# A change to a kernel

A Trainium2 kernel in raw Bass. Each change is traced through the code before it is run; then its result is given, and at the end why.

## The inputs

From the reference program:

~~~python
D_MODEL = 1024
BATCH = 1
SEQ = 512
DEPTH = 2
PLE_DIM = 256
HEAD_DIM = 64
SB_WIDTH = D_MODEL // 4
SB_HEADS = SB_WIDTH // HEAD_DIM
MLA_WIDTH = D_MODEL // 2
MLA_HEADS = MLA_WIDTH // HEAD_DIM
MLA_NOPE_DIM = 64
MLA_ROPE_DIM = 32
MLA_V_DIM = HEAD_DIM
MLA_Q_RANK = 384
MLA_KV_RANK = 256
CONV_WIDTH = D_MODEL // 4
CONV_K = 3
MIX_WIDTH = SB_WIDTH + MLA_WIDTH + CONV_WIDTH
IN_SIZES = (SB_WIDTH, SB_WIDTH, SB_WIDTH,
            MLA_Q_RANK, MLA_KV_RANK, MLA_ROPE_DIM,
            CONV_WIDTH, CONV_WIDTH, CONV_WIDTH)
IN_WIDTH = sum(IN_SIZES)
D_FF = 2816
Q_BLOCK = 128
ROPE_BASE = 10000.0
EPS = 1e-6
NEG_INF = -1e30
N_HEADS_A = 12
N_KV_A = 4
IDX_HEADS = 8
IDX_DIM = 64
IDX_ROPE_DIM = 32
TOPK_MAX = 256
DIL_PATTERNS = ((128, 1), (512, 4), (2048, 16))
HEADS_PER_DIL = 4
N_MEM_HEADS = 4
MEM_TOKENS = 256
D_FF_2 = ((8 * D_MODEL // 3 + 255) // 256) * 256
BLK = 128
ROPE_THETA = 10000.0
NEG = -1e30
A_IN = sum(A_SIZES)
B_IN = sum(B_SIZES)
def setup_inputs(seed=0):
    out = dict(first_inputs(seed))
    for name, value in second_inputs(seed + 1).items():
        if name != "x":
            out[name + "_2"] = value
    return out
def setup_inputs(seed=0):
    import zlib
    import numpy as np
    out = dict(_drawn_inputs(seed))
    spreads = {}
    factors = {'g_mla_q': 6.565,
     'g_mla_kv': 4.512,
     'g_ple_pre': 3.488,
     'l0_norm_mix_2': 7.922,
     'l0_norm_mem_2': 8.0,
     'l0_norm_ffn_2': 7.766,
     'l1_norm_mix_2': 8.0,
     'l1_norm_mem_2': 22.373,
     'l1_norm_ffn_2': 21.551}
    for name, (base, spread) in spreads.items():
        noise = np.random.default_rng([zlib.crc32(name.encode()), seed]).standard_normal(out[name].shape)
        drawn = base * np.exp(spread * noise) if base else spread * noise
        out[name] = __import__('jax').numpy.asarray(drawn.astype(out[name].dtype))
    for name, factor in factors.items():
        out[name] = (out[name] * factor).astype(out[name].dtype)
    return out
~~~

## The kernel

This version passes the check below. Parts that the changes do not touch are left out, as marked.

~~~python
from contextlib import ExitStack, contextmanager
import numpy as np
import concourse.bass as bass
from concourse import mybir
P = 128
D, S, DEPTH = 1024, 512, 2
KD = D // P
QB = S // P
PLE = 256
HD = 64
FF = 2816
KF = FF // P
# ... lines 13 to 40 left out
C_ID, C_TRI, C_ONEN, C_PMLA, C_PFULL, C_PIDX = range(0, 6 * P, P)
NC_F = 6 * P
M_STRICT, M_BAND, M_CAUSAL, M_DIL16 = 0, P, 2 * P, 3 * P
NM = 4 * P
# ... lines 45 to 70 left out
    def now(self, s):
        return self._value(s) + self.credit.get(s.name, 0)
# ... lines 73 to 86 left out
def program(nc, A, trips):
    ctx = ExitStack()
    at = [-(-nc.sbuf_base // 32) * 32]
    def region(n):
        o = at[0]
        at[0] += n
        assert at[0] <= nc.sbuf_usable_end, at[0]
# ... lines 94 to 103 left out
    slot_at = [region(8 * KB) for _ in range(RING)]
# ... lines 105 to 115 left out
    cf = sb("cf", [P, NC_F])
    mb = sb("mb", [P, NM], BF16)
    identb = sb("identb", [P, P], BF16)
# ... lines 119 to 146 left out
    VMEM = {"dsa": sb("VMEMa", [P, MB, 4 * HD], offset=ar + 80 * KB), "dil": sb("VMEMb", [P, MB, 4 * HD], offset=ar + 48 * KB)}
# ... lines 148 to 154 left out
    OH = {"dsa": sb("OHa", [P, KD, S], F32R, offset=ar + 56 * KB), "dil": sb("OHb", [P, KD // 2, S], F32R, offset=ar + 56 * KB), "mla": HH}
    OL = {"dsa": sb("OLa", [P, KD, S], F32R, offset=ar + 16 * KB), "dil": sb("OLb", [P, KD // 2, S], F32R, offset=ar + 64 * KB), "mla": HL}
    for kind in ("dsa", "dil"):
# ... lines 158 to 165 left out
    PRT = {"mla": sb("PRTa", [P, 4 * S], offset=SQo)}
    PRT["dsa"] = PRT["dil"] = PRT["mem_dsa"] = PRT["mem_dil"] = sb("PRTb", [P, 8 * S], offset=HHo)
# ... lines 168 to 175 left out
    PA, PB, PC, PD = (ctx.enter_context(nc.psum_tensor(f"ps{x}", [P, 2, S], F32)) for x in "ABCD")
    MS_Y, MS_X = PD[:, 0], PD[:, 1]
    credit = {}
    def sem(name, start=0):
        credit[name] = start
        return ctx.enter_context(nc.semaphore(name))
# ... lines 182 to 201 left out
    yb_ready = sem("yb_ready")
# ... lines 203 to 225 left out
    ident, tri, onen = cf[:, C_ID:C_ID + P], cf[:, C_TRI:C_TRI + P], cf[:, C_ONEN:C_ONEN + P]
# ... lines 227 to 232 left out
    def mla_rows():
        for c in range(MH // 2):
            for b in range(QB):
                for half in range(2):
                    h, n, cols = 2 * c + half, (b + 1) * P, slice(b * P, (b + 1) * P)
                    r, t = slice(64 * half, 64 * half + 64), slice(32 * (h % 4), 32 * (h % 4) + 32)
                    yield h, None, [(QM[r, c, cols], PROJ[r, c, 0:n], None, 0, 0, n),
                                    (QM[t, 4 + h // 4, cols], PROJ[t, C_KR, 0:n], mb[:, M_CAUSAL:M_CAUSAL + P], b * P, 0, n)], \
                        [VTM[:, j, h * HD:(h + 1) * HD] for j in range(b + 1)], cols
    def dsa_rows():
        for c in range(6):
            for b in range(QB):
                for half in range(2):
                    r = slice(64 * half, 64 * half + 64)
                    kv = 2 * (c // 3) + half
                    n = (b + 1) * P
                    yield 2 * c + half, PROJ[r, c, b * P:(b + 1) * P], \
                        [(PROJ[r, 6 + c // 3, 0:n], SEL[b][:, :], 0, 0, n)], \
                        [VT[:, 0, j, kv * HD:(kv + 1) * HD] for j in range(b + 1)], slice(b * P, (b + 1) * P)
    DIL_PAIRS = [(c, b) for c in range(2) for b in range(QB)]
    dil_bank = lambda j, x: (PA, PB)[j % 2][:, x]
    dil_first = lambda b: 0 if b > 0 else P
    dil_stat = lambda c, b, x: (2 * c + x) * QB + b
    dil_part = lambda b, g: slice(dil_first(b), 2 * P) if g == 0 else slice(2 * P, S)
    def dil_probs(j, x):
        i = 2 * j + x
        return (PR, PR2)[i // 8][:, i % 8 * S:(i % 8 + 1) * S]
    def dil_turns(j):
        b = DIL_PAIRS[j][1]
        return [(x, k) for x in range(2) for k in range(0 if b > 0 else 1, 4)]
    def dil_values(c, b, x, k):
        hc = slice((2 * c + x) * HD, (2 * c + x + 1) * HD)
        return (VT[:, 0, b - 1 + k, hc], slice(b * P, (b + 1) * P)) if k < 2 else (VT[:, k - 1, b, hc], slice(b, S, QB))
    dil_turned_at = lambda j, i: (j % 4 * 8 + i) * P
    dil_turn_bank = lambda t: (PC, PA)[t % 4 // 2][:, t % 2]
    def mem_rows(first_q, values):
        for c in range(2):
            for b in range(QB):
                for h in (2 * c, 2 * c + 1):
                    r = slice(64 * (h % 2), 64 * (h % 2) + 64)
                    yield h, PROJ[r, first_q + h // 2, b * P:(b + 1) * P], \
                        [(KVM[r, h // 2, :], None, 0, 0, MEM)], \
                        [values[:, j, h * HD:(h + 1) * HD] for j in range(MB)], slice(b * P, (b + 1) * P)
    CHUNKS = {"dsa": [10, 11, 12, 13, 14, 15] + list(range(10)) + [16, 17], "dil": list(range(IN_DIL))}
    QUERIES = {"dsa": [0, 1, 2, 3, 4, 5, 16, 17], "dil": [0, 1, 6, 7, 12, 13, 18, 19]}
    INDEX, MEMORY_ROUNDS = 8, 10
    index_weight_bank = PB[:, 0]
    logit_bank = lambda i: (PB, PC)[i % 4 // 2][:, i % 2]
    MASKED = MS_X[:, 0:P]
    MEMORY_AT = (8, 9, 12, 13)
    LOGITS = [(b, h) for b in range(1, QB) for h in range(IDXH)]
    RAN = {"mla": lambda: list(mla_rows()), "dsa": lambda: list(dsa_rows()),
           "mem_dsa": lambda: list(mem_rows(16, VMEM["dsa"])), "mem_dil": lambda: list(mem_rows(18, VMEM["dil"]))}
# ... lines 286 to 291 stand in the diff
        if which == "mem_dil":
            return PRM[:, i % 8 * MEM:(i % 8 + 1) * MEM]
        return PR[:, i % 8 * S:(i % 8 + 1) * S]
    def turned_slots(which):
        return PRT[which].shape[-1] // (2 * S)
    def turned(which, pair, block):
        at = pair % turned_slots(which) * 2 * S + block * P
        return PRT[which][:, at:at + P]
    def pair_blocks(pair):
        return len(pair[0][3]) + len(pair[1][3])
    def row_width(row):
        return max(seg[-2] + seg[-1] for seg in row[2])
    def groups(blocks):
        return [(g, min(4, blocks - g)) for g in range(0, blocks, 4)]
    def pairs_of(which):
        rows = RAN[which]()
        return [rows[i:i + 2] for i in range(0, len(rows), 2)]
    def rope_list(which):
        if which == "key":
            return [(PROJ[:, C_KR], P, tabM, C_PMLA)]
        if which == "idx":
            return [(PROJ[:, c], P, tabI, C_PIDX) for c in (14, 10, 11, 12, 13)]
        if which == "dsa":
            return [(PROJ[:, c], P, tabF, C_PFULL) for c in range(8)]
        return [(PROJ[:, 6 * g + c], P, tabF, C_PFULL) for g in range(3) for c in range(4)]
    def v_list(which):
        if which == "sb":
            return [([PROJ[:, C_SV + c, b * P:(b + 1) * P] for b in range(QB)], VT[:, 0, :, c * P:(c + 1) * P]) for c in range(2)]
        if which == "mla":
            return [([PROJ[:, C_SV + c, b * P:(b + 1) * P] for b in range(QB)], VTM[:, :, c * P:(c + 1) * P]) for c in range(4)]
        if which == "dsa":
            return [([PROJ[:, 8 + c, b * P:(b + 1) * P] for b in range(QB)], VT[:, 0, :, c * P:(c + 1) * P]) for c in range(2)]
        if which in ("mem_dsa", "mem_dil"):
            return [([KVM[:, 2 + c, b * P:(b + 1) * P] for b in range(MB)], VMEM[which[4:]][:, :, c * P:(c + 1) * P]) for c in range(2)]
        out = [([PROJ[:, 4 + c, b * P:(b + 1) * P] for b in range(QB)], VT[:, 0, :, c * P:(c + 1) * P]) for c in range(2)]
        for g in (1, 2):
            out += [([PROJ[:, 6 * g + 4 + c, b::QB] for b in range(QB)], VT[:, g, :, c * P:(c + 1) * P]) for c in range(2)]
        return out
    em_bank = lambda m: (PA if m < 2 else PB)[:, m % 2]
    ple_bank = lambda g: (PC, PA, PB, PC)[g // 2][:, g % 2]
    gate_bank = lambda m: (PA[:, 0], PA[:, 1], PC[:, 0])[m % 3]
    up_bank = lambda m: (PB[:, 0], PB[:, 1], PC[:, 1])[m % 3]
    mix_bank = lambda p: (PB, PC)[p // 2][:, p % 2] if p < 4 else PA[:, p % 2]
    gate_square = lambda m: YSS[:] if m == 0 else SQ[:, 1] if m == KD - 1 else MS_X
    SB_PAIRS = [(c, b) for c in range(2) for b in reversed(range(QB))]
# ... lines 337 to 339 left out
    sb_bank = lambda i: (PB, PA)[i // 2 % 2][:, i % 2, 0:sb_w(SB_UNITS[i][1])]
# ... lines 341 to 345 left out
    def _(sp):
# ... lines 347 to 352 left out
        def ring(pieces, lag=RING):
            nonlocal turn
            for _ in range(pieces):
# ... lines 356 to 360 left out
        def border():
# ... lines 362 to 365 left out
        def ffn():
            border()
# ... lines 368 to 370 left out
        with n.loop(DEPTH):
            ffn()
            border()
# ... lines 374 to 377 left out
            border()
        border()
# ... lines 380 to 382 left out
        for k in range(KD):
            sp.wait_ge(yb_ready, DEPTH * KD + k + 1)
# ... lines 385 to 387 left out
    def _(pool):
# ... lines 389 to 398 left out
        def ring(pieces, tiles=TILES):
            nonlocal turn
            for _ in range(pieces):
# ... lines 402 to 406 left out
        def border():
# ... lines 408 to 416 left out
        def ffn():
            border()
# ... lines 419 to 424 left out
            down()
        with n.loop(DEPTH):
            ffn()
            border()
            rounds(12)
            rounds(MH, KQ + KKV)
            rounds(KD)
            ffn()
            ring(RING)
            split(RING, TILES)
            split(RING + 1, TILES)
            n.full(hl_ready, KD)
            ring(RING)
        border()
        rounds(12)
        pool.wait_ge(ch_ready, n.now(ch_ready) + DEPTH * (KQ + KKV) + KD)
        for half in (slice(0, 4), slice(4, 8)):
            pool.tensor_tensor(NL[:, half], NRAW[:, half], NH[:, half], ALU.subtract).then_inc(cl_ready, 4)
        rounds(4 + KD)
        plain_ffn()
        n.full(hl_ready, KD)
        rounds(IN_DIL + 4 + KD // 2)
        plain_ffn()
    @block.tensor
    def _(pe):
        n = Counts(pe, credit, trips)
        pe.sem_inc(piece_used, AHEAD)
        taken = 0
        def next_slot():
            nonlocal taken
            taken += 1
            return (taken - 1) % RING
        def piece(slot, out, hi, lo, tiles, start=True, stop=True, cols=(0, P), first_tile=0, done=piece_used):
            for t in range(tiles):
                w = slice((first_tile + t) * P + cols[0], (first_tile + t) * P + cols[1])
                pe.matmul(out, WH[slot][:, w], hi[:, t], start=start and t == 0, stop=False)
                pe.matmul(out, WL[slot][:, w], hi[:, t], start=False, stop=False)
                mm = pe.matmul(out, WH[slot][:, w], lo[:, t], start=False, stop=stop and t == tiles - 1)
            if done is not None:
                mm.then_inc(done, 1)
        def chunk_high(slot, out, k):
            w = slice(k * P, (k + 1) * P)
            pe.matmul(out, WH[slot][:, w], HH[:, k], start=k == 0, stop=False)
            pe.matmul(out, WL[slot][:, w], HH[:, k], start=False, stop=False)
        def chunk_low(slot, out, k):
# ... lines 470 to 477 stand in the diff
                for slot, out in four[2:]:
                    chunk_high(slot, out, k)
                    chunk_low(slot, out, k)
            pe.wait_ge(w_split, n.full(w_split, 2))
            for k in range(KD):
                pe.wait_ge(hh_ready, n.full(hh_ready))
                for slot, out in four[:2]:
                    chunk_high(slot, out, k)
                if k > 0:
                    second_pair(k - 1)
                pe.wait_ge(hl_ready, n.full(hl_ready))
                for slot, out in four[:2]:
                    chunk_low(slot, out, k)
            second_pair(KD - 1)
        def first_by_chunk(out):
            slot = next_slot()
            pe.wait_ge(w_split, n.full(w_split))
            for k in range(KD):
                pe.wait_ge(hh_ready, n.full(hh_ready))
                pe.wait_ge(hl_ready, n.full(hl_ready))
                chunk_high(slot, out, k)
                chunk_low(slot, out, k)
        def whole(out, slot=None):
            slot = next_slot() if slot is None else slot
            pe.wait_ge(w_split, n.full(w_split))
            piece(slot, out, HH, HL, KD)
        def whole_around_mean_square(out, slot):
            pe.wait_ge(w_split, n.full(w_split))
            piece(slot, out, HH, HL, KD // 2, stop=False, done=None)
            mean_square_x()
            piece(slot, out, HH[:, KD // 2:], HL[:, KD // 2:], KD // 2, start=False, first_tile=KD // 2)
        def mean_square_x():
            pe.wait_ge(xsum_ready, n.full(xsum_ready))
            pe.matmul(MS_X, onen, Y[:, 0], start=True, stop=True).then_inc(xms_ready, 1)
        def ffn(normed=True, embedding=False):
            if normed:
                first_four((gate_bank(0), up_bank(0), gate_bank(1), up_bank(1)))
                whole_around_mean_square(gate_bank(2), RING)
                whole(up_bank(2), RING + 1)
            else:
                first_by_chunk(gate_bank(0))
                whole(up_bank(0))
                mean_square_x()
                for m in (1, 2):
                    whole(gate_bank(m))
# ... lines 523 to 535 left out
            with n.loop(2):
                for m in range(4):
                    output_room(normed)
                    for q, tiles in enumerate(DOWN):
                        pe.wait_ge(hid_ready, hid + 8 * q + tiles)
                        pe.wait_ge(w_split, n.full(w_split))
                        piece(next_slot(), PC[:, m % 2], HIDH[:, 8 * q:], HIDL[:, 8 * q:], tiles, q == 0, q == 2)
            if normed and not embedding:
                mean_square_y()
        def embed_and_gates():
            held = (next_slot(), next_slot())
            made, taken_before = n.now(em_done), n.now(pj_done)
            n.full(em_done, KD)
            def embed(m):
                if m >= 4:
                    pe.wait_ge(em_done, made + m - 1)
                piece(held[m // 4], em_bank(m), PH, PL, 2, first_tile=2 * (m % 4), done=piece_used if m % 4 == 3 else part_done)
            def third_gate(k):
                if k == 0:
                    pe.wait_ge(w_split, n.full(w_split))
                    pe.wait_ge(em_done, made + 2)
                chunk_high(RING, ple_bank(2), k)
                chunk_low(RING, ple_bank(2), k)
            pe.wait_ge(yss_step, n.full(yss_step, KD - 2))
            pe.matmul(MS_Y, onen, YSS[:], start=True, stop=False)
            pe.wait_ge(p_ready, n.full(p_ready, 2))
            pe.wait_ge(w_split, n.full(w_split, 2))
            embed(0)
            pe.wait_ge(ysq_ready, n.full(ysq_ready, KD))
            pe.matmul(MS_Y, onen, SQ[:, 1], start=False, stop=True).then_inc(ms_ready, 1)
            for m in range(1, 4):
                embed(m)
            pair = [(next_slot(), ple_bank(g)) for g in range(2)]
            pe.wait_ge(w_split, n.full(w_split, 2))
            for k in range(KD):
                pe.wait_ge(hh_ready, n.full(hh_ready))
                for slot, out in pair:
                    chunk_high(slot, out, k)
                if k >= 4:
                    third_gate(2 * k - 8)
                pe.wait_ge(hl_ready, n.full(hl_ready))
                for slot, out in pair:
                    chunk_low(slot, out, k)
                if k < 4:
                    embed(4 + k)
                else:
                    third_gate(2 * k - 7)
            pe.wait_ge(em_done, n.now(em_done))
            whole(ple_bank(3), RING + 1)
            mean_square_x()
            for g in range(4, KD):
# ... lines 587 to 592 stand in the diff
            if normed:
                pe.wait_ge(out_free, n.room(out_free))
            else:
                pe.wait_ge(x_ready, n.full(x_ready) - 2)
        def mean_square_y():
            pe.wait_ge(yss_step, n.full(yss_step, KD - 2))
            pe.matmul(MS_Y, onen, YSS[:], start=True, stop=False)
            pe.wait_ge(ysq_ready, n.full(ysq_ready, KD))
            pe.matmul(MS_Y, onen, SQ[:, 1], start=False, stop=True).then_inc(ms_ready, 1)
        def squares(k, width=S, out=MS_X, some=None):
            for i in some or range(k):
                pe.wait_ge(sq_ready, n.full(sq_ready))
                pe.matmul(out[:, 0:width], onen, SQ[:, i % 2, 0:width],
                          start=i == 0, stop=i == k - 1).then_inc(sq_used, 1)
        def project_mix():
            first_four([mix_bank(p) for p in range(4)])
            whole_around_mean_square(mix_bank(4), RING)
            whole(mix_bank(5), RING + 1)
            n.room(pj_done, 6)
            for p in range(6, IN_A):
                pe.wait_ge(pj_done, n.room(pj_done))
                whole(PA[:, p % 2])
                if p == 7:
                    squares(KQ, out=MS_Y)
                if p == 8:
                    squares(KKV, out=MS_X)
                    rotate(rope_list("key"))
                if p == SB_V_AT:
                    pe.wait_ge(rot_done, n.now(rot_done))
                    to_tokens("sb")
        def to_tokens(which):
            if which != "sb":
                pe.wait_ge(pj_done, n.now(pj_done))
                pe.wait_ge(rot_done, n.now(rot_done))
                pe.wait_ge(pt_done, n.now(pt_done))
            for v, tokens in enumerate(v_list(which)):
                to_token(tokens, v)
        def to_token(tokens, v):
            pe.wait_ge(vt_done, n.room(vt_done))
            for b, s in enumerate(tokens[0]):
                t = pe.transpose(PC[:, v % 2, b * P:(b + 1) * P], s, ident)
            t.then_inc(vt_ready, 1)
        def stick_breaking_and_latent_heads():
            def z(u):
                c, b = SB_PAIRS[u]
# ... lines 638 to 646 left out
                for x in range(2):
                    pe.matmul(sb_bank(2 * u + x)[:, 0:P], identb[:], mb[:, M_STRICT:M_STRICT + P], start=False, stop=True).then_inc(z_ready, 1)
            def r(i):
                c, b, x = SB_UNITS[i]
                pe.wait_ge(zsp_ready, n.full(zsp_ready))
                for k in range(b, QB):
                    o = sb_bank(i)[:, (k - b) * P:]
                    at = slice(sb_at(k), sb_at(k) + sb_w(k))
                    mm = pe.matmul(o, tri if k == b else onen, SBL[:, x, at], start=False, stop=k == QB - 1, skip_group_check=True)
# ... lines 656 to 665 left out
            def latent_pieces(m):
# ... lines 667 to 675 left out
                if m % 2 == 1:
                    piece(slot, PC[:, 0], CH, CL, KQ, done=None)
                    piece(slot, PC[:, 1], CH[:, KQ:], CL[:, KQ:], KKV, first_tile=KQ)
                else:
                    turned_queries = m // 2 < 2
                    piece(slot, PC[:, 0], CH[:, KQ:], CL[:, KQ:], KKV, done=None if turned_queries else piece_used)
                    if turned_queries:
                        piece(slot, PC[:, 1], CH, CL, KQ, first_tile=KKV)
            def turn_latents(c):
# ... lines 685 to 688 left out
                if c < 2:
                    n.room(rot_done)
                    pe.matmul(PD[:, 1], cf[:, C_PMLA:C_PMLA + P], QM[:, 4 + c], start=True, stop=True).then_inc(rot_ready, 1)
                pe.wait_ge(vt_done, n.now(vt_done))
                n.room(vt_done)
                for b, src in enumerate(v_list("mla")[c][0]):
                    t = pe.transpose(latent_value_bank(c)[:, b * P:(b + 1) * P], src, ident)
# ... lines 696 to 718 left out
        def rotate(ropes, first=0):
            for v, (src, rows, tab, perm) in enumerate(ropes):
                pe.wait_ge(rot_done, n.room(rot_done))
                pe.matmul(PC[0:rows, (first + v) % 2], cf[0:rows, perm:perm + rows], src[0:rows], start=True, stop=True).then_inc(rot_ready, 1)
        def dil_scores():
# ... lines 724 to 726 left out
            tokens = v_list("mem_dil") + v_list("dil")
            for j, (c, b) in enumerate(DIL_PAIRS):
# ... lines 729 to 739 left out
                for x in range(2):
                    pe.matmul(dil_bank(j, x)[:, dil_first(b):2 * P], identb[:], mb[:, M_BAND + dil_first(b):M_CAUSAL + P],
                              start=False, stop=True, skip_group_check=True)
                    mm = pe.matmul(dil_bank(j, x)[:, 2 * P:S], identb[:], mb[:, M_CAUSAL:M_DIL16 + P],
                                   start=False, stop=True, skip_group_check=True)
                mm.then_inc(s_ready, 1)
                to_token(tokens[j], j)
            n.full(p_exp, 2 * len(DIL_PAIRS))
        def dil_exchange():
            pe.wait_ge(xm_ready, n.full(xm_ready))
            for layout, at in ((0, E_TO_STEP), (1, E_TO_BLOCK)):
                mm = pe.matmul(MS_X[:, layout * P:(layout + 1) * P], exch[:, at:at + P], XM[:, layout].rearrange("p r n -> p (r n)"),
                               start=layout == 0, stop=layout == 1, skip_group_check=True)
            mm.then_inc(x_got, 1)
        def dil_weigh():
            base, out_base = n.now(pt_done), n.now(ol_ready)
            turns, weighed = 0, 0
            for j in range(len(DIL_PAIRS) + 2):
                if j < len(DIL_PAIRS):
                    blocks = dil_turns(j)
                    pe.wait_ge(p_norm, n.full(p_norm, 2))
                    for g, m in groups(len(blocks)):
                        pe.wait_ge(pt_done, base + max(turns - 3, 0))
                        for i, (x, k) in enumerate(blocks[g:g + m]):
                            t = pe.transpose(dil_turn_bank(turns)[:, i * P:(i + 1) * P], dil_probs(j, x)[:, k * P:(k + 1) * P], ident)
                        t.then_inc(pt_ready, 1)
                        turns += 1
                if j >= 2:
                    c, b = DIL_PAIRS[j - 2]
                    blocks = dil_turns(j - 2)
                    if j == 2:
                        pe.wait_ge(ol_ready, out_base)
                    weighed += len(groups(len(blocks)))
                    pe.wait_ge(pt_done, base + weighed)
                    for i in sorted(range(len(blocks)), key=lambda i: (blocks[i][1], blocks[i][0])):
                        x, k = blocks[i]
                        v, cols = dil_values(c, b, x, k)
                        at = dil_turned_at(j - 2, i)
                        mm = pe.matmul(PD[64 * x:64 * x + 64, c, cols], v, PRT["dil"][:, at:at + P], start=b == 0 and k == 1,
                                       stop=b == QB - 1 and k == 3, skip_group_check=True)
                    mm.then_inc(pv_done, 1)
            n.room(pt_done, turns)
            n.full(ol_ready, 2)
        def attend(which):
            pairs = pairs_of(which)
            ahead, late = ahead_of(which)
            pe.wait_ge(rot_done, n.now(rot_done))
            pe.wait_ge(vt_done, n.now(vt_done))
# ... lines 788 to 793 stand in the diff
                for s in range(last + 1):
                    for x, (h, q, segs, values, cols) in enumerate(pairs[j]):
                        qa, key, mask, at_mask, at_key, w = (q, *segs[s]) if q is not None else segs[s]
                        mm = pe.matmul(score_bank(which, 2 * j + x)[:, at_key:at_key + w], qa, key, start=s == 0,
                                       stop=s == last and mask is None, skip_group_check=True)
                for x, (h, q, segs, values, cols) in enumerate(pairs[j]):
                    for seg in segs:
                        mask, at_mask = seg[-4], seg[-3]
                        if mask is not None:
                            mm = pe.matmul(score_bank(which, 2 * j + x)[:, at_mask:at_mask + mask.shape[-1]], identb[:], mask,
                                           start=False, stop=True, skip_group_check=True)
                mm.then_inc(s_ready, 1)
            def turn_pair(j):
                nonlocal turns
                pe.wait_ge(p_norm, n.full(p_norm, 2))
                blocks = [probs(which, 2 * j + x)[:, b * P:(b + 1) * P] for x in range(2) for b in range(len(pairs[j][x][3]))]
                for g, m in groups(len(blocks)):
                    pe.wait_ge(pt_done, n.room(pt_done))
                    for b in range(m):
                        t = pe.transpose(PC[:, turns % 2, b * P:(b + 1) * P], blocks[g + b], ident)
                    t.then_inc(pt_ready, 1)
                    turns += 1
            def weigh(j):
                nonlocal weighed
                if j == 0:
                    pe.wait_ge(ol_ready, out_base)
                if j % 4 == 0 and j >= 8:
                    pe.wait_ge(ol_ready, out_base + j // 4 - 1)
                weighed += len(groups(pair_blocks(pairs[j])))
                pe.wait_ge(pt_done, turned_base + weighed)
                blocks = len(pairs[j][0][3])
                for b in range(blocks):
                    for x, (h, q, segs, values, cols) in enumerate(pairs[j]):
                        o = PD[64 * x:64 * x + 64, (h // 2) % 2, cols]
                        mm = pe.matmul(o, values[b], turned(which, j, x * blocks + b), start=b == 0, stop=b == blocks - 1,
                                       skip_group_check=True)
                mm.then_inc(pv_done, 1)
            for j in range(len(pairs) + late + 1):
                if j < len(pairs):
                    scores(j)
                if which == "mem_dil" and j == 1:
                    dil_exchange()
                if which == "mem_dil" and j == 6:
                    pe.wait_ge(x_taken, n.full(x_taken))
                if 0 <= j - late < len(pairs):
# ... lines 839 to 843 left out
        def out_projection(which, normed=True):
            pe.wait_ge(ol_ready, n.now(ol_ready))
            pe.wait_ge(pt_done, n.now(pt_done))
            with n.loop(KD // 4):
                for j in range(4):
                    output_room(normed)
                    pe.wait_ge(w_split, n.full(w_split))
                    piece(next_slot(), PC[:, j % 2], OH[which], OL[which], KD)
# ... lines 852 to 855 left out
        def next_piece(p, between=()):
            pe.wait_ge(pj_done, n.room(pj_done))
            pe.wait_ge(w_split, n.full(w_split))
            slot, at = next_slot(), 0
            for stop, then in (*between, (KD, None)):
                if stop > at:
                    piece(slot, PA[:, p % 2], HH[:, at:], HL[:, at:], stop - at, at == 0, stop == KD, first_tile=at,
                          done=piece_used if stop == KD else None)
                at = stop
                if then is not None:
                    then()
        def project_dsa():
# ... lines 868 to 875 left out
            def index_weights():
                pe.wait_ge(vt_done, n.room(vt_done))
                for b in range(QB):
                    t = pe.transpose(index_weight_bank[:, b * P:(b + 1) * P], PROJ[:, 15, b * P:(b + 1) * P], ident)
                t.then_inc(vt_ready, 1)
                pe.matmul(MASKED, identb[:], mb[:, M_CAUSAL:M_CAUSAL + P], start=True, stop=True).then_inc(mask_ready, 1)
            def rotate_chunk(c):
                src, rows, tab, perm = rope_list("dsa")[c]
# ... lines 884 to 887 left out
                pe.matmul(MS_Y, cf[:, perm:perm + P], src, start=True, stop=True).then_inc(rot_ready, 1)
# ... lines 889 to 902 left out
            memory_squares(3)
            pe.wait_ge(vt_done, n.now(vt_done))
            logits(0)
            for p in range(INDEX, INDEX + 4):
                i = 6 * (p - INDEX) + 2
                if p == INDEX:
                    pe.wait_ge(rot_done, n.now(rot_done))
                next_piece(p, ((2, lambda: logits(i)), (5, lambda: logits(i + 2))))
                if i + 4 < len(LOGITS):
                    logits(i + 4)
                rotate_chunk(p - INDEX)
            for p in range(INDEX + 4, IN_DSA):
                next_piece(p)
                if p - INDEX < 8:
                    rotate_chunk(p - INDEX)
            pe.wait_ge(lr_used, used + len(LOGITS))
        def project_dil():
            first_by_chunk(PB[:, 0])
            whole(PB[:, 1])
            mean_square_x()
            n.room(pj_done, 2)
            ropes = rope_list("dil")
            for p in range(2, IN_DIL):
                next_piece(p)
                g, c = p // 6, p % 6
                if g < 3 and c >= 4:
                    rotate(ropes[4 * g + 2 * (c - 4):4 * g + 2 * (c - 4) + 2])
                if 4 <= p < 8:
                    memory_squares(p - 4)
        def memory_heads():
            pe.wait_ge(ch_ready, n.full(ch_ready, KD))
            pe.wait_ge(cl_ready, n.full(cl_ready, KD))
            for c in range(4):
                pe.wait_ge(pj_done, n.room(pj_done))
                pe.wait_ge(w_split, n.full(w_split))
                piece(next_slot(), PA[:, c % 2, 0:MEM], NH, NL, KD)
        pe.wait_ge(cf_in, 16)
        with n.loop(DEPTH):
            ffn()
            n.full(x_ready, KD)
            project_mix()
            stick_breaking_and_latent_heads()
            n.full(ol_ready, 4)
            attend("mla")
            out_projection("mla")
# ... lines 948 to 953 stand in the diff
            if kind == "dsa":
                project_dsa()
                memory_heads()
                to_tokens("mem_dsa")
                to_tokens("dsa")
                attend("mem_dsa")
                pe.wait_ge(sel_ready, n.full(sel_ready, QB))
                attend("dsa")
            else:
                project_dil()
                memory_heads()
                dil_scores()
                attend("mem_dil")
                dil_weigh()
            if kind == "dsa":
                out_projection("dsa", False)
            else:
                pe.wait_ge(ol_ready, n.now(ol_ready))
                pe.wait_ge(pt_done, n.now(pt_done))
                for m in range(KD):
                    output_room(False)
                    if m % 2 == 0:
                        pe.wait_ge(w_split, n.full(w_split))
                        held = next_slot()
                    piece(held, PC[:, m % 2], OH["dil"], OL["dil"], 4, first_tile=4 * (m % 2), done=piece_used if m % 2 else part_done)
            ffn(False)
        mean_square_x()
    @block.scalar
    def _(act):
        n = Counts(act, credit, trips)
        def load(dst, src, s):
            act.dma_start(dst, src).then_inc(s, 16)
        act.sem_inc(out_free, 2)
        act.sem_inc(vt_done, 2)
        load(VALL[:], A["vec"], vec_in)
        for k in range(0, KD, 2):
            load(X[:, k:k + 2], A["x"][:, k:k + 2], x_in[k // 2])
        load(cf[:], A["cf"], cf_in)
        load(MRAW[:], A["mask"], consts_in)
        def tables_for(what):
            act.nop(nofuse=True)
            if what == LOG_EXP:
                act.preload_act_table_set(what)
            else:
                act.preload_act_table(what)
# ... lines 999 to 1027 left out
        def squares(chunks, bank, size, out, extra=0.0, w=S):
# ... lines 1029 to 1032 left out
            rstd(bank, out, size, rc_ready, extra, w)
# ... lines 1034 to 1060 left out
        def outputs(pieces, tabs=()):
            if tabs:
                tables_for(ACT.Sin)
            for m in range(KD):
# ... lines 1065 to 1067 left out
                act.activation(SQ[:, m % 2], PC[:, m % 2], ACT.Square).then_inc(ysq_ready, 1)
                act.activation(Y[:, m], PC[:, m % 2], ACT.Copy).then_inc(out_free, 1)
# ... lines 1070 to 1083 left out
        def to_token(tokens, v):
            src, dst = tokens
            act.wait_ge(vt_ready, n.full(vt_ready))
            bank = PC[:, v % 2, 0:len(src) * P].rearrange("p (b c) -> p b c", c=P)
            act.activation(dst, bank, ACT.Copy).then_inc(vt_done, 1)
        def dil_exponentials():
            tokens = v_list("mem_dil") + v_list("dil")
            for j, (c, b) in enumerate(DIL_PAIRS):
                act.wait_ge(nm_ready, n.full(nm_ready))
                for x in range(2):
                    at = dil_stat(c, b, x)
                    for g in range(2):
                        part = dil_part(b, g)
                        ins = act.activation(dil_probs(j, x)[:, part], dil_bank(j, x)[:, part], ACT.Exp, bias=ST[:, g, 0, at:at + 1],
                                             accum_out=ST[:, g, 1, at:at + 1])
# ... lines 1099 to 1103 left out
        def dil_weigh():
            used_base, turns = n.now(pv_done), 0
            for j in range(len(DIL_PAIRS) + 2):
                if j < len(DIL_PAIRS):
                    if j >= 4:
                        act.wait_ge(pv_done, used_base + j - 3)
                    for g, m in groups(len(dil_turns(j))):
                        at = dil_turned_at(j, g)
                        act.wait_ge(pt_ready, n.full(pt_ready))
                        act.activation(PRT["dil"][:, at:at + m * P], dil_turn_bank(turns)[:, 0:m * P], ACT.Copy).then_inc(pt_done, 1)
                        turns += 1
                if j >= 2 and (j - 1) % 4 == 0:
                    c = (j - 2) // 4
                    act.wait_ge(pv_done, used_base + j - 1)
                    act.activation(OH["dil"][:, c], PD[:, c], ACT.Copy).then_inc(oh_ready, 1)
            n.full(pv_done, len(DIL_PAIRS))
        def stick_breaking():
# ... lines 1121 to 1134 left out
            for u in range(len(SB_PAIRS) + 1):
# ... lines 1136 to 1140 left out
                if u % 2 == 0 and u < MH:
                    act.wait_ge(vt_ready, n.full(vt_ready))
                    act.activation(v_list("mla")[u // 2][1], latent_value_bank(u // 2).rearrange("p (b c) -> p b c", c=P),
# ... lines 1144 to 1150 left out
        def attend(which):
            pairs = pairs_of(which)
            ahead, late = ahead_of(which)
# ... lines 1154 to 1161 left out
            def copy_turned(j):
# ... lines 1163 to 1166 left out
                for g, m in groups(pair_blocks(pairs[j])):
                    at = j % slots * 2 * S + g * P
                    act.wait_ge(pt_ready, n.full(pt_ready))
                    act.activation(PRT[which][:, at:at + m * P], PC[:, turns % 2, 0:m * P], ACT.Copy).then_inc(pt_done, 1)
                    turns += 1
            for j in range(len(pairs) + late + 1):
                if which == "mem_dil" and j == 3:
# ... lines 1174 to 1186 left out
        with n.loop(DEPTH) as layer:
# ... lines 1188 to 1200 left out
            attend("mla")
# ... lines 1202 to 1207 left out
            for m in range(KD + 1):
# ... lines 1209 to 1212 left out
                if m > 0:
                    act.wait_ge(yb_ready, n.full(yb_ready))
# ... lines 1215 to 1221 left out
        for kind in ("dsa", "dil"):
            pieces = IN_DSA if kind == "dsa" else IN_DIL
# ... lines 1224 to 1227 left out
            load(*((tabI[:], saved["I"]) if kind == "dsa" else (exch[:], A["exch"])), late_in)
            act.wait_ge(mem_in, n.full(mem_in, 16))
            squares([NRAW[:, k] for k in range(KD)], MS_Y, D, YSS, w=MEM)
            def memory_high(k):
                gain = w_col((W_MEM0 if kind == "dsa" else W_MEM1) + k)
                if kind == "dsa":
# ... lines 1234 to 1238 left out
            if kind == "dsa":
# ... lines 1240 to 1242 left out
                for i, (b, h) in enumerate(LOGITS):
                    bank = logit_bank(i)[:, 0:(b + 1) * P]
                    act.wait_ge(lg_ready, n.full(lg_ready))
                    act.activation(bank, bank, ACT.Relu).then_inc(lr_ready, 1)
# ... lines 1247 to 1251 left out
            if kind == "dsa":
                to_tokens("mem_dsa")
                to_tokens("dsa")
                attend("mem_dsa")
                attend("dsa")
            else:
                dil_exponentials()
                attend("mem_dil")
                dil_weigh()
            n.full(piece_used, KD if kind == "dsa" else KD // 2)
            pre_norm(lambda k: w_col((W_FFN0 if kind == "dsa" else W_FFN1) + k))
            ffn(False)
            pre_norm((lambda k: w_col(W_MIX1 + k)) if kind == "dsa" else None)
    @block.vector
    def _(dve):
# ... lines 1267 to 1299 left out
        def plain_residual(per, gain):
# ... lines 1301 to 1316 left out
            for m in range(KD):
# ... lines 1318 to 1321 left out
                dve.tensor_tensor(X[:, m], X[:, m], PC[:, m % 2], ALU.add).then_inc(x_ready, 1)
# ... lines 1323 to 1330 left out
        def ffn(normed=True, embedding=False):
            dve.wait_ge(rs_ready, n.full(rs_ready))
            def hidden(m, at):
# ... lines 1334 to 1342 left out
                dve.tensor_tensor(HIDL[:, at].rearrange("p a n -> p (a n)"), US[:, j],
                                  HIDH[:, at].rearrange("p a n -> p (a n)"), ALU.subtract).then_inc(hid_ready, 1)
# ... lines 1345 to 1366 left out
        def project_mix():
# ... lines 1368 to 1374 left out
            for p in range(IN_A):
# ... lines 1376 to 1382 left out
                if p >= 12:
                    for _ in range(1 if p < 14 else 2):
                        convolution_step(step_at // 5, step_at % 5)
                        step_at += 1
        def stick_breaking_and_latent_heads():
# ... lines 1388 to 1393 left out
            def latent_pieces(m):
# ... lines 1395 to 1398 left out
                if m % 2 == 1:
                    dve.tensor_tensor(QM[:, c], PC[:, 0], RY[:], ALU.mult)
                    ins = dve.tensor_tensor(PROJ[:, c], PC[:, 1], YSS[:], ALU.mult)
                else:
                    if c < 2:
                        dve.tensor_tensor(QM[:, 4 + c], PC[:, 1], RY[:], ALU.mult)
                    ins = dve.tensor_tensor(PROJ[:, C_SV + c], PC[:, 0], YSS[:], ALU.mult)
# ... lines 1406 to 1422 left out
        def low_of(src, c, which="mla"):
# ... lines 1424 to 1444 left out
        def turn(ropes, bank=None, first=0):
            for v, (src, rows, tab, perm) in enumerate(ropes):
                dve.wait_ge(rot_ready, n.full(rot_ready))
                got = (PC[:, (first + v) % 2] if bank is None else bank)[0:rows]
# ... lines 1449 to 1457 left out
        def attend(which, half_rounds=0):
            pairs = pairs_of(which)
            ahead, late = ahead_of(which)
# ... lines 1461 to 1466 left out
            def peak(j):
                at = 2 * j % 8
                w = row_width(pairs[j][0])
                dve.wait_ge(s_ready, n.full(s_ready))
                dve.tensor_reduce(stat[:, at:at + 2, 0:1], (PA, PB)[j % 2][:, :, 0:w], AX.X, ALU.max,
                                  negate=True).then_inc(nm_ready, 2)
            def normalize(j):
                at = 2 * j % 8
                dve.wait_ge(p_exp, n.full(p_exp, 2))
                step(dve.reciprocal(stat[:, at:at + 2, 2:3], stat[:, at:at + 2, 1:2]))
                for x, row in enumerate(pairs[j]):
                    p = probs(which, 2 * j + x)[:, 0:row_width(row)]
                    dve.tensor_scalar(p, p, stat[:, at + x, 2:3], None, ALU.mult).then_inc(p_norm, 1)
            for j in range(len(pairs) + late + 1):
                if which == "mem_dil" and j in (1, 2, 4):
# ... lines 1482 to 1491 left out
        def dil_peaks():
            for j, (c, b) in enumerate(DIL_PAIRS):
                both = ST[:, :, 0].rearrange("p g (h b) -> p h g b", b=QB)[:, 2 * c:2 * c + 2, :, b:b + 1]
                banks = (PA, PB)[j % 2][:, :, :].rearrange("p x (g n) -> p x g n", g=2)
# ... lines 1496 to 1531 left out
        def dil_normalize():
            for j, (c, b) in enumerate(DIL_PAIRS):
                for x in range(2):
                    at = dil_stat(c, b, x)
                    for g in range(2):
                        p = dil_probs(j, x)[:, dil_part(b, g)]
                        ins = dve.tensor_scalar(p, p, XF[:, g, at:at + 1], None, ALU.mult)
                    ins.then_inc(p_norm, 1)
            for c in range(2):
                low_of(PD[:, c], c, "dil")
        def take(kind, p):
            m = CHUNKS[kind][p]
            dve.wait_ge(piece_used, n.full(piece_used))
            dve.scalar_tensor_tensor(out=PROJ[:, m], in0=mix_bank(p) if kind == "dsa" or p < 2 else PA[:, p % 2],
# ... lines 1546 to 1548 left out
        def memory_low(kind, some=range(KD)):
            for k in some:
                dve.wait_ge(ch_ready, n.full(ch_ready))
                dve.scalar_tensor_tensor(out=NL[:, k], in0=NRAW[:, k], scalar=w_col((W_MEM0 if kind == "dsa" else W_MEM1) + k),
                                         in1=NH[:, k], op0=ALU.mult, op1=ALU.subtract).then_inc(cl_ready, 1)
        def take_memory(c):
# ... lines 1555 to 1557 left out
            dve.tensor_tensor(KVM[:, c], PA[:, c % 2, 0:MEM], YSS[:, 0:MEM], ALU.mult).then_inc(pj_done, 1)
# ... lines 1559 to 1607 left out
        for ins in (dve.memset(lnsc[:], float(np.log(MQ ** -0.5))),
                    dve.tensor_copy(mb[:], MRAW[:]), dve.tensor_copy(identb[:], ident)):
# ... lines 1610 to 1612 left out
        with n.loop(DEPTH) as layer:
# ... lines 1614 to 1624 left out
            attend("mla")
# ... lines 1626 to 1635 left out
            for m in range(KD + 1):
# ... lines 1637 to 1641 left out
                if m > 0:
                    dve.wait_ge(sg_ready, n.full(sg_ready))
                    dve.nop(nofuse=True)
                    dve.tensor_tensor(Y[:, m - 1], ple_bank(m - 1), PROJ[:, m - 1], ALU.mult).then_inc(yb_ready, 1)
                    n.full(yb_ready)
# ... lines 1647 to 1652 left out
        for kind in ("dsa", "dil"):
            dve.wait_ge(rs_ready, n.full(rs_ready))
            if kind == "dsa":
# ... lines 1656 to 1664 left out
                dve.tensor_copy(SEL[0][:], mb[:, M_CAUSAL:M_CAUSAL + P]).then_inc(sel_ready, 1)
# ... lines 1666 to 1668 left out
                ropes = rope_list("dsa")
# ... lines 1670 to 1679 left out
                for p in range(INDEX + 4, IN_DSA):
                    turned_chunk = p - INDEX < 8
                    for _ in range(2 if turned_chunk else 3):
# ... lines 1683 to 1693 left out
                attend("dsa")
            else:
# ... lines 1696 to 1698 left out
                ropes = rope_list("dil")
# ... lines 1700 to 1716 left out
                attend("mem_dil")
                dil_normalize()
            plain_residual((1, 1) if kind == "dsa" else (0, 1), lambda k: w_col((W_FFN0 if kind == "dsa" else W_FFN1) + k))
            ffn(False)
            plain_residual((3, 3), (lambda k: w_col(W_MIX1 + k)) if kind == "dsa" else None)
        dve.wait_ge(rs_ready, n.full(rs_ready))
        for k in range(KD):
            dve.scalar_tensor_tensor(out=Y[:, k], in0=X[:, k], scalar=w_col(W_FINAL + k), in1=RS[:],
                                     op0=ALU.mult, op1=ALU.mult).then_inc(yb_ready, 1)
def constants():
    cf = np.zeros((P, NC_F), np.float32)
    k = np.arange(P)
    cf[k, C_ID + k] = 1
    cf[:, C_TRI:C_TRI + P] = -(k[:, None] >= k[None, :]).astype(np.float32)
    cf[:, C_ONEN:C_ONEN + P] = -1
    inv = np.zeros((P, 3), np.float32)
    for col, (c, starts, half) in enumerate(((C_PMLA, (0, 32, 64, 96), ROPE // 2), (C_PFULL, (0, 64), HD // 2), (C_PIDX, (0, 64), 16))):
        f = (np.float32(BASE) ** (-np.arange(half, dtype=np.float32) / np.float32(half))).astype(np.float32)
        for s in starts:
            for i in range(half):
                cf[s + half + i, c + s + i] = -1
                cf[s + i, c + s + half + i] = 1
# ... lines 1739 to 1750 left out
    return cf, inv, m, exch
def tiles(w, m, width=P):
    return w[:, m * P:m * P + width].reshape(-1, P, width).transpose(1, 0, 2)
def weight_stream(a):
    out = np.zeros((PIECES, P, TILES, P), np.float32)
    at = 0
    def put(*parts):
        nonlocal at
        t = 0
        for w in parts:
            out[at, :, t:t + w.shape[1], :w.shape[2]] = w
            t += w.shape[1]
        at += 1
# ... lines 1764 to 1771 left out
    for l in range(DEPTH):
# ... lines 1773 to 1784 left out
        heads = lambda w, at, some: tiles(w[:, some, at].reshape(w.shape[0], P), 0)
# ... lines 1786 to 1827 left out
    assert at == PIECES, (at, PIECES)
# ... lines 1829 to 1840 left out
def lay_out(a):
    chunks = lambda x: np.ascontiguousarray(x.T.reshape(-1, P, x.shape[0]).transpose(1, 0, 2))
    cf, inv, masks, exch = constants()
    p = a["p"][:, 0]
    return {"x": chunks(a["x"][0]), "w": weight_stream(a), "vec": vectors(a, inv), "cf": cf, "mask": masks, "exch": exch,
# ... lines 1846 to 1852 left out
def kernel(**inputs):
# ... lines 1854 to 1857 left out
    for _ in range(2):
# ... lines 1859 to 1863 left out
~~~

## The check

Each version is built for the chip and then run in the instruction-level simulator with its race detector on. The run must end, and the outputs must be finite and agree with the reference within bounds. A version can fail by a data race, a semaphore race, a deadlock, NaN or inf, wrong values, a read of memory that it has not written, or a refusal by the build. The simulator fills memory that was never written with NaN and refuses most reads of bytes that still belong to an earlier tile. The race detector takes semaphore waits and drains, with what follows from them, as order. Queue order serves between TensorE's matmuls and transposes, except in the row-tile case below; on another engine it does not order a compute instruction's write after an earlier compute instruction's read, whatever the distance. It also counts as data races, when nothing orders them, two engines on one PSUM bank and 32-partition quadrant, reads included; two matmuls from different row tiles of one tiling mode into one bank and quadrant; and two Pool instructions in which different Q7 cores both read or both write the same 16 partitions, the cores being counted from each operand's start partition. A wait on an engine's compute instruction covers its earlier compute instructions. Most reads of SBUF or PSUM bytes last written under another tensor's name are refused, padding included.

## Change 1, to the kernel above

~~~diff
--- before.py
+++ after.py
@@ -286,6 +286,7 @@
     O_AT = {"mla": 2, "dsa": 0, "dil": 0, "mem_dsa": 6, "mem_dil": 2}
     def ahead_of(which):
         return 2, 3
+    KEPT = {"border": 3 * S, "gated": 3 * S, "mla": 2 * S - P, "dsa": 2 * S, "mem_dil": 2 * S}
     def score_bank(which, i):
         return (PA, PB)[i % 4 // 2][:, i % 2]
     def probs(which, i):
@@ -470,8 +471,14 @@
             mm = pe.matmul(out, WH[slot][:, k * P:(k + 1) * P], HL[:, k], start=False, stop=k == KD - 1)
             if k == KD - 1:
                 mm.then_inc(piece_used, 1)
+        def keep_clock(bank, columns):
+            for at in range(0, columns, S):
+                w = min(S, columns - at)
+                pe.matmul(bank[:, 0:w], ident, cf[:, 0:w], start=True, stop=True)
         def first_four(outs):
             four = [(next_slot(), out) for out in outs]
+            if "border" in KEPT:
+                keep_clock(outs[0], KEPT["border"])
             def second_pair(k):
                 if k == 0:
                     pe.wait_ge(w_split, n.full(w_split, 2))
@@ -587,6 +594,7 @@
                 if g >= 6:
                     pe.wait_ge(yb_ready, n.now(yb_ready) + g - 5)
                 whole(ple_bank(g))
+            pe.wait_ge(yb_ready, n.now(yb_ready) + 3)
             n.full(yb_ready, KD)
             n.room(pj_done, KD)
         def output_room(normed):
@@ -788,6 +796,8 @@
             exp_base, out_base, turned_base = n.now(p_exp), n.now(ol_ready), n.now(pt_done)
             turns, weighed = 0, 0
             def scores(j):
+                if j == ahead and which in KEPT:
+                    keep_clock(PC[:, 0], KEPT[which])
                 if j >= ahead or which == "mem_dil":
                     pe.wait_ge(p_exp, exp_base + 2 * (j - ahead) + 2)
                 last = len(pairs[j][0][2]) - 1
@@ -948,6 +958,7 @@
             ffn(embedding=True)
             n.full(x_ready, 2 * KD)
             embed_and_gates()
+            keep_clock(PA[:, 0], KEPT["gated"])
             mean_square_y()
             n.full(x_ready, KD)
         for kind in ("dsa", "dil"):
~~~

### Trace

1. Hunks in order.
 - H1 adds the dict `KEPT`, a column count per site.
 - H2 adds `keep_clock(bank, columns)`: fp32 identity matmuls, `ident` against `cf[:, 0:w]`, no increment. `first_four` now runs it on `outs[0]` before its `w_split` wait.
 - H3 adds a PE wait for `yb_ready` at now + 3, before `n.full(yb_ready, KD)`.
 - H4 runs `keep_clock(PC[:, 0], KEPT[which])` in `scores` when j == 2, for "mla", "dsa" and "mem_dil", before the `p_exp` wait.
 - H5 runs it on `PA[:, 0]` between `embed_and_gates()` and `mean_square_y()`.

2. Operands and shapes. "border" and "gated" 1536 give w = 512 three times; "mla" 896 gives 512 and 384; the others give 512 twice. `cf` has 768 columns, so `cf[:, 0:512]` lies inside it. Each output is at most 512 fp32, one bank. Both operands have one dtype, and 128 rows give a full tile. `cf` is filled by DMA, and `pe.wait_ge(cf_in, 16)` stands before the loop, so no unwritten read occurs.

3. Does leftover data or an accumulation bit survive? Each dummy has `start=True, stop=True`. In `first_four` the same bank next gets `chunk_high` with `start=k == 0`, which clears the bits of the bank and overwrites, as the Trainium skill's page "PSUM — Partial Sum Buffer" states for the first matmul of a group. In `attend` the next writer of `PC[:, 0]` is the transpose in `turn_pair`, and ACT copies only 0:m*P, columns just transposed. No value leaks.

4. H2, `ffn()` on trip 0: `gate_bank(0)` = `PA[:, 0]`, never used. For `project_mix`, `mix_bank(0)` = `PB[:, 0]`, earlier `up_bank(0)`, `up_bank(3)` and so on. The down loop waits for `hid_ready` up to hid + 8*2 + the last tile count, all 22 tiles. The printed increment sits on the `HIDL` subtract, which follows the hidden inputs' PSUM reads, so the bank is free.

5. H2, `ffn(embedding=True)` after "mla": `PA[:, 0]` held scores, read by the DVE peak and the ACT exponential. PE waited for `p_norm` for every pair, and `normalize` waits for `p_exp` first. Then `out_projection` writes only `PC` and, through `mean_square_y()`, `MS_Y` on the printed lines. Ordered.

6. H3 and H5. `ple_bank`: g=2 is `PA[:, 0]`, g=4 is `PB[:, 0]`, g=6 is `PC[:, 0]`. DVE's product m=3 reads `ple_bank(2)` and makes the third `yb_ready`; it waits for `sg_ready`, so ACT's part is earlier. The old wait uses the same scale: g=6 waits +1 for `ple_bank(0)`, g=7 waits +2. So +3 frees exactly `PA[:, 0]`. All eight `whole(ple_bank(g))` are already queued before it, so the three products do not need a later PE instruction: no cycle. DVE alone increments the semaphore on the printed lines.

7. After the loop, `CHUNKS`/`mix_bank` suggest `project_dsa` also begins with `first_four` on `PB[:, 0]` (its opening is left out). Could the dummy hit `ple_bank(4)`, product five, while only +3 was waited for? `mean_square_y()` follows H5 and waits for `ysq_ready` by KD; the squares of Y come after `act.wait_ge(yb_ready, ...)`, which covers the products. The +3 gap is filled before any later `first_four`, trip 1's `ffn()` included.

8. H4, "dsa": `PC[:, 0]` was last used by turns of "mem_dsa". Its last `weigh` waits for `pt_done` at `turned_base + weighed`, all ACT copies. At j=2, `j - late` is -1, so no turn of this call has begun.

9. H4, "mem_dil": `dil_scores` sent 8 token groups through `PC[:, v % 2]`. `attend` opens with `vt_done` at `n.now`, and `now` adds the credit of 2, so every copy has finished. Rotations end at `rot_done`. `dil_turn_bank` is used only afterwards.

10. H4, "mla": `PC[:, 0]` last held `latent_pieces(7)`, read by DVE into `QM[:, 3]`. `rot_done` covers only c < 2 and `vt_done` is ACT's. The `p_exp` wait would cover DVE through `nm_ready`, but the dummies stand before it. Whether PE waits for the last piece at the end of `stick_breaking_and_latent_heads` lies in left-out lines 696 to 718. This stays open; no printed line shows a race.

11. Row tiles: 64-row score matmuls go to `PA` and `PB`, and their reads are finished before any dummy there; `PC` sees full tiles in these stretches. No mixing is visible.

12. Forecast: no certain fault. The riskiest new access is the "mla" dummy on `PC[:, 0]`, whose closing wait is not printed; a data race there is the only alternative. Of the printed risks, the sharpest is `PA[:, 0]` in H5, closed by `pe.wait_ge(yb_ready, n.now(yb_ready) + 3)`. A pass is expected.

Verdict before the run: it passes the check (chance of passing: 74 in 100).

### Result

The version passed the check. It also gave the right result on a Trainium2 chip.

## Why change 1 passed

A near version read memory that it had not written, or went out of bounds:

~~~text
RuntimeError: Attempt to read data for sbuf tensor identb_61 (id: 18) accessed memory that's uninitialized
~~~

From that version to this one:

~~~diff
--- before.py
+++ after.py
@@ -287,5 +287,5 @@
     def ahead_of(which):
         return 2, 3
-    KEPT = {"border": 12, "gated": 14, "mla": 6, "dsa": 10, "dil": 10}
+    KEPT = {"border": 3 * S, "gated": 3 * S, "mla": 2 * S - P, "dsa": 2 * S, "mem_dil": 2 * S}
     def score_bank(which, i):
         return (PA, PB)[i % 4 // 2][:, i % 2]
@@ -472,7 +472,8 @@
             if k == KD - 1:
                 mm.then_inc(piece_used, 1)
-        def keep_clock(bank, products):
-            for _ in range(products):
-                pe.matmul(bank, identb[:], mb[:], start=True, stop=True)
+        def keep_clock(bank, columns):
+            for at in range(0, columns, S):
+                w = min(S, columns - at)
+                pe.matmul(bank[:, 0:w], ident, cf[:, 0:w], start=True, stop=True)
         def first_four(outs):
             four = [(next_slot(), out) for out in outs]
~~~

The easiest place to break was the first call. On trip 0, `first_four` issues `keep_clock(outs[0], KEPT["border"])` before its `w_split` waits, so only what stands earlier on the TensorE queue protects the operands. Here both are slices of `cf`. `pe.wait_ge(cf_in, 16)` stands before the loop, and `load(cf[:], A["cf"], cf_in)` fills the whole tensor, so `ident` and `cf[:, 0:w]` are written. `w` is at most 512 of 768 columns.

The near version issued `pe.matmul(bank, identb[:], mb[:], start=True, stop=True)` in the same place. The message names `identb` as uninitialized. VectorE makes `identb` and `mb` with `dve.tensor_copy`, and no printed TensorE wait before the loop covers those copies. The message gives no instruction, but every later call follows the `hid_ready` waits of trip 0's `ffn`, which cover the copies, so the failing call is this first one.

The rule, that a version can fail by a read of memory that it has not written, comes from the check and the message. In the passing kernel `identb` is used by later mask matmuls. Before them `ffn` waits for `hid_ready`, which VectorE increments after the copies, and a wait on an engine's compute instruction covers its earlier compute instructions.

The outputs are harmless: each dummy has `start=True`, and the bank's next group starts afresh. For `PA[:, 0]` the added wait of `yb_ready` at +3 covers the product that reads `ple_bank(2)`.

The trace in hindsight. The forecast was right. Step 2 decided it, by closing the `cf` operands with `pe.wait_ge(cf_in, 16)`; the near version broke on its operands at that point. Step 6 is false in "All eight `whole(ple_bank(g))`": there are five, for g = 3 to 7, while banks 0 to 2 are filled by `chunk_high` and `chunk_low`. Its conclusion stands, because all eight banks' products are still issued before the wait. Step 10 left the "mla" dummy on `PC[:, 0]` open, resting on left-out lines; the clean run settles it for the simulator, without showing which line orders it. Step 7 rested partly on the left-out opening of `project_dsa`. Step 12 ranked bank reuse as riskiest; the near version failed on an operand instead.

To carry over. When filler matmuls are put ahead of a stage's first waits, check that each operand's writer is already waited for on TensorE at the very first call: a constant loaded by a waited DMA is safe where a copy made by another engine may not be.
